# Two residual blocks mixing state-space, recurrent, window, delta-rule and memory branches

A Trainium2 kernel in Tile, and a series of changes to it. Each change is traced through the code, then its result is given.

The kernel keeps 256 tokens of width 1024 in the SBUF tile X and runs two blocks of projections, token mixers and residual adds over it. Activations and weights are split into a high and a low F32R part, and `mm3` forms each product of a large projection with three matmuls into PSUM. These projections use the four `pp` banks, and the mixers use the four `pm` banks. `Weave` interleaves the mixers, written as generators, with the main program, so it fixes the order in which the code writes tensor instructions. Large buffers share the single-slot tags b0 to b9, and the framework adds the waits for data and for slots.

## The inputs

The reference program's inputs, by name, type and shape:

~~~text
x: float32 [1, 256, 1024]
mix_pre_norm: float32 [1, 1024]
mix_post_norm: float32 [1, 1024]
w_in: float32 [1, 1024, 6672]
ssm_conv_w: float32 [1, 4, 1536]
ssm_conv_b: float32 [1, 1536]
ssm_dt_bias: float32 [1, 16]
ssm_a_log: float32 [1, 16]
ssm_d: float32 [1, 16]
ssm_norm: float32 [1, 1024]
w_proj_ssm: float32 [1, 1024, 1024]
lru_conv_w: float32 [1, 4, 1024]
lru_conv_b: float32 [1, 1024]
lru_wr: float32 [1, 16, 64, 64]
lru_br: float32 [1, 16, 64]
lru_wi: float32 [1, 16, 64, 64]
lru_bi: float32 [1, 16, 64]
lru_lambda: float32 [1, 1024]
w_proj_lru: float32 [1, 1024, 1024]
gate_b: float32 [1, 2, 1024]
w_out: float32 [1, 1024, 1024]
ffn_pre_norm: float32 [1, 1024]
ffn_post_norm: float32 [1, 1024]
w_ffn_up: float32 [1, 1024, 6144]
ffn_conv_w: float32 [1, 3, 6144]
ffn_conv_b: float32 [1, 6144]
w_ffn_down: float32 [1, 3072, 1024]
mem_2: float32 [1, 256, 1024]
norm_pre_2: float32 [1, 1024]
norm_post_2: float32 [1, 1024]
norm_mem_2: float32 [1, 1024]
w_in_2: float32 [1, 1024, 9992]
conv_w_2: float32 [1, 4, 1536]
a_log_2: float32 [1, 4]
dt_bias_2: float32 [1, 4]
dn_norm_2: float32 [1, 128]
gm_norm_2: float32 [1, 512]
spatial_w_2: float32 [1, 4, 128, 128]
spatial_b_2: float32 [1, 4, 128]
sinks_2: float32 [1, 8]
w_mem_kv_2: float32 [1, 1024, 1024]
w_up_2: float32 [1, 4, 512, 1024]
w_out_2: float32 [1, 1024, 1024]
~~~

## The kernel

This version passes the check below. Parts that the changes do not touch are left out, as marked.

~~~python
from contextlib import ExitStack
import concourse.bass as bass
import concourse.tile as tile
from concourse import mybir
from concourse._compat import with_exitstack
from concourse.masks import make_identity
F32 = mybir.dt.float32
F32R = mybir.dt.float32r
AF = mybir.ActivationFunctionType
ALU = mybir.AluOpType
AX = mybir.AxisListType
P = 128
S = 256
D = 1024
NT = D // P
HW = 1024
EPS = 1e-6
NEG = -float(2.0**100)
NTP = 5
COLS = (
    ("mix_pre_norm", 8),
    ("ssm_conv_w", 48),
# ... lines 23 to 39 left out
COL = {}
NCOL = 0
# ... lines 42 to 44 left out
ROWS = (
# ... lines 46 to 52 left out
ROW = {}
NROW = 0
# ... lines 55 to 57 left out
class Weights:
    def __init__(self, tc, pool, chunks, raw_bufs, bufs):
        self.tc, self.nc, self.pool = tc, tc.nc, pool
        self.halves = [c[h] for c in chunks for h in range(2)]
        self.raw_bufs, self.bufs = raw_bufs, bufs
        self.nd = self.ns = self.i = 0
        self.raw, self.hl = {}, {}
        self.behind = None
        self.first = False
    def load(self, n):
        n = min(n, len(self.halves))
        while self.nd < n:
            j = self.nd
            raw = self.pool.tile([P, HW], F32, tag="wraw", name=f"wraw{j}", bufs=self.raw_bufs)
# ... lines 72 to 84 left out
    def _split(self, n):
        nc = self.nc
        n = min(n, len(self.halves))
        while self.ns < n:
# ... lines 89 to 91 left out
            hi = self.pool.tile([P, HW], F32R, tag="whi", name=f"whi{j}", bufs=self.bufs)
            lo = self.pool.tile([P, HW], F32R, tag="wlo", name=f"wlo{j}", bufs=self.bufs)
# ... lines 94 to 107 left out
class Weave:
    def __init__(self, per_tick):
        self.tick, self.per_tick = 0, per_tick
        self.sides, self.events = {}, {}
    def event(self, name):
        self.events[name] = self.tick
    def add(self, name, gen):
        self.sides[name] = [gen, 0]
    def ready(self, w):
        if isinstance(w, tuple):
            return w[0] in self.events and self.tick >= self.events[w[0]] + w[1]
        return self.tick >= w
# ... lines 120 to 127 left out
    def join(self, name):
        while name in self.sides:
            w = self.sides[name][1]
            assert not isinstance(w, tuple) or w[0] in self.events, (name, w)
            self.step(name)
    def run(self, main):
        for w in main:
            if w is not None:
                self.join(w)
                continue
            self.tick += 1
            n = 0
            for name in list(self.sides):
                if n < self.per_tick and name in self.sides and self.ready(self.sides[name][1]):
                    self.step(name)
                    n += 1
@with_exitstack
def two_blocks_kernel(
    ctx: ExitStack,
    tc: tile.TileContext,
    x: bass.AP,
    mem: bass.AP,
    memT: bass.AP,
    pcol: bass.AP,
    prow: bass.AP,
    wsm: bass.AP,
    lruw: bass.AP,
    wsT: bass.AP,
    lvl: bass.AP,
    post: bass.AP,
    gbias: bass.AP,
    w_in: bass.AP,
    w_pa: bass.AP,
    w_pb: bass.AP,
    w_o: bass.AP,
    w_mk: bass.AP,
    w_mv: bass.AP,
    w_fu: bass.AP,
    w_fd: bass.AP,
    w_in2: bass.AP,
# ... lines 168 to 170 left out
):
    nc = tc.nc
    cp = ctx.enter_context(tc.tile_pool(name="cp", bufs=1))
    wp = ctx.enter_context(tc.tile_pool(name="wp", bufs=1))
    big = ctx.enter_context(tc.tile_pool(name="big", bufs=1))
    tp = ctx.enter_context(tc.tile_pool(name="tp", bufs=2))
    sm = ctx.enter_context(tc.tile_pool(name="sm", bufs=2))
    pp = ctx.enter_context(tc.tile_pool(name="pp", bufs=4, space=bass.MemoryType.PSUM))
    pm = ctx.enter_context(tc.tile_pool(name="pm", bufs=4, space=bass.MemoryType.PSUM))
    dp = ctx.enter_context(tc.tile_pool(name="dp", bufs=1, space=bass.MemoryType.DRAM))
    def bank(name):
        return pm.tile([P, 512], F32, tag="pm", name=name)
    def pbank(name):
        return pp.tile([P, 512], F32, tag="pp", name=name)
    def act8(tag, name, dt=F32, n=NT):
        return big.tile([P, n, S], dt, tag=tag, name=name)
    def tmp(name, n=512, tag="t", bufs=NTP):
        return tp.tile([P, n], F32, tag=tag, bufs=bufs, name=name)
    def v2(ap):
        return ap.rearrange("p (j t) -> p j t", j=2)
    def v4(ap):
        return ap.rearrange("p (h c) -> p h c", h=4)
    chunks = (
# ... lines 194 to 206 left out
    W = Weights(tc, wp, chunks, 3, 5)
    X = big.tile([P, 2, D], F32, tag="X", name="X")
    nc.sync.dma_start(X[:, 0, :], x[0:P, :])
    nc.scalar.dma_start(X[:, 1, :], x[P : 2 * P, :])
    pc = cp.tile([P, NCOL], F32, name="pc")
    nc.sync.dma_start(pc, pcol)
    W.load(2)
    wsmall = cp.tile([P, 8, 24], F32, name="wsmall")
    nc.sync.dma_start(wsmall, wsm.rearrange("p (k c) -> p k c", k=8))
    W.load(3)
    pr = cp.tile([P, NROW], F32, name="pr")
    nc.sync.dma_start(pr, prow)
    def col(name, i):
        c = COL[name] + i
        return pc[:, c : c + 1]
    def row(name):
        r = ROW[name]
        return pr[:, r : r + dict(ROWS)[name]]
    ident = cp.tile([P, P], F32, name="ident")
    ident2r = cp.tile([P, 2 * P], F32R, name="ident2r")
    identr = ident2r[:, 0:P]
    one = cp.tile([P, P], F32, name="one1")
    triu = cp.tile([P, P], F32, name="triu")
    low2r = cp.tile([P, 2 * P], F32R, name="low2r")
    sel16 = cp.tile([P, 16], F32R, name="sel16")
    sel4 = cp.tile([P, 4], F32R, name="sel4")
    swmr = cp.tile([P, 3 * P], F32R, name="swmr")
    eps1 = cp.tile([P, 1], F32, name="eps1")
    epsq = cp.tile([P, 1], F32, name="epsq")
    warm = cp.tile([P, 1], F32, name="warm")
    def constants():
        nc.vector.memset(eps1, EPS)
        nc.vector.memset(epsq, EPS * 128.0)
        nc.scalar.sqrt(warm, eps1)
        make_identity(nc, ident)
        nc.gpsimd.memset(one, 1.0)
        nc.gpsimd.affine_select(
            out=triu, in_=one, compare_op=ALU.is_ge, fill=0.0, base=0,
            pattern=[[1, P]], channel_multiplier=-1,
        )
        tril = tmp("tril", P)
        nc.gpsimd.affine_select(
            out=tril, in_=one, compare_op=ALU.is_ge, fill=0.0, base=0,
            pattern=[[-1, P]], channel_multiplier=1,
        )
        for i in range(2):
            nc.vector.tensor_copy(ident2r[:, i * P : (i + 1) * P], ident)
        for sel, n in ((sel16, 16), (sel4, 4)):
            nc.vector.tensor_tensor(out=sel, in0=ident[:, 0:n], in1=ident[:, n : 2 * n],
                                    op=ALU.add)
        for i in range(2):
            nc.vector.tensor_scalar(low2r[:, i * P : (i + 1) * P], triu, -NEG, NEG,
                                    op0=ALU.mult, op1=ALU.add)
        for i in (0, 2):
            nc.vector.tensor_scalar(swmr[:, i * P : (i + 1) * P], tril, -NEG, NEG,
                                    op0=ALU.mult, op1=ALU.add)
        nc.vector.tensor_scalar(swmr[:, P : 2 * P], tril, NEG, None, op0=ALU.mult)
    def split(hi, lo, src):
        i = nc.scalar.copy(hi, src)
        nc.vector.tensor_tensor(out=lo, in0=src, in1=hi.bitcast(F32), op=ALU.subtract)
        return i
    def small_w(c0, n, nm):
        a = cp.tile([P, 16 * n + P], F32R, name=f"{nm}a")
        nc.gpsimd.memset(a[:, 16 * n : 16 * n + P].bitcast(F32), 0.0)
        v = a[:, 0 : 16 * n].rearrange("p (k c) -> p k c", k=8)
        split(v[:, :, 0:n], v[:, :, n : 2 * n], wsmall[:, :, c0 : c0 + n])
        return a
    def small_proj(o, hh, hl, a, n, nm):
        pf = bank(f"{nm}f")
        for k in range(8):
            w = a[:, 2 * n * k : 2 * n * k + P]
            nc.tensor.matmul(pf[:, 0:S], w, hh[:, k, :], start=k == 0, stop=False)
            nc.tensor.matmul(pf[:, 0:S], w, hl[:, k, :], start=False, stop=k == 7)
            if k == 3:
                yield 1
        f = sm.tile([P, S], F32, tag="spf", name=f"{nm}_f", bufs=1)
# ... lines 283 to 285 left out
        for tt in range(2):
            nc.tensor.transpose(ps[:, tt * P : (tt + 1) * P], f[:, tt * P : (tt + 1) * P],
                                ident)
        nc.vector.tensor_reduce(
            o, ps[:, 0:S].rearrange("p (t c) -> p t c", t=2)[:, :, 0 : 2 * n].rearrange(
                "p t (a c) -> p t c a", a=2), axis=AX.X, op=ALU.add)
    def rows(o, src, nm, wait):
        n = src.shape[2]
        cat = sm.tile([P, 2, P], F32R, tag="cat", name=f"{nm}_cat", bufs=1)
        nc.gpsimd.memset(cat.bitcast(F32), 0.0)
        split(cat[:, :, 0:n], cat[:, :, n : 2 * n], src)
        yield wait
        pT = bank(nm)
        for tt in range(2):
            nc.tensor.transpose(pT[:, tt * P : (tt + 1) * P], cat[:, tt].bitcast(F32), ident)
        w = o.shape[1] - S
        nc.vector.tensor_copy(o[:, w : w + S], pT[:, 0:S])
        if w:
            nc.vector.tensor_copy(o[:, 0:P], pT[:, P:S])
    def softplus(o, v, n, nm):
        ab = sm.tile([P, n], F32, tag="spa", name=f"{nm}_ab", bufs=1)
        nc.vector.tensor_scalar(ab, v, -1.0, None, op0=ALU.mult)
        nc.vector.tensor_tensor(out=ab, in0=ab, in1=v, op=ALU.max)
        e = sm.tile([P, n], F32, tag="spe", name=f"{nm}_e", bufs=1)
        nc.scalar.activation(e, ab, AF.Exp, scale=-1.0)
        den = sm.tile([P, n], F32, tag="spd", name=f"{nm}_den", bufs=1)
# ... lines 312 to 314 left out
        s2 = sm.tile([P, n], F32, tag="sps", name=f"{nm}_s2", bufs=1)
        nc.vector.tensor_tensor(out=s2, in0=e, in1=e, op=ALU.mult)
        q = sm.tile([P, n], F32, tag="spq", name=f"{nm}_q", bufs=1)
# ... lines 318 to 323 left out
    def mm3(o, wh, wl, xh, xl, first, last):
        nc.tensor.matmul(o, wh, xh, start=first, stop=False)
        nc.tensor.matmul(o, wh, xl, start=False, stop=False)
        nc.tensor.matmul(o, wl, xh, start=False, stop=last)
    def proj_fm(name, xh, xl, kouter=False):
        wh, wl = W.next()
        if kouter:
# ... lines 331 to 347 left out
        return ps, v2(b)
    def proj_tm(name, xk, nchunk, done, halve=False, before=None):
        w2 = (512, S if halve else 512)
        ps = [[(c0, pbank(f"{name}_{tt}{c0}")) for c0 in range(0, 512, w2[tt])]
              for tt in range(2)]
        for c in range(nchunk):
# ... lines 354 to 356 left out
            for tt in range(2):
                t = slice(tt * P, (tt + 1) * P)
                for c0, b in ps[tt]:
# ... lines 360 to 369 left out
                    yield
    def rstd(o, ss, scale):
        nc.vector.tensor_tensor(out=o, in0=ss[:, 0:1], in1=ss[:, 1:2], op=ALU.add)
        i = nc.scalar.activation(o, o, AF.Sqrt, bias=eps1, scale=scale)
        nc.vector.reciprocal(o, o)
        return i
    def norm_tm(h, src, nm, whole=False):
        ss = sm.tile([P, 2], F32, tag="nss", name=f"{nm}_ss", bufs=4)
        r = sm.tile([P, 1], F32, tag="nr", name=f"{nm}_r", bufs=4)
        if whole:
            nc.scalar.activation(h, src, AF.Square, accum_out=ss[:, 0:1])
            a = nc.scalar.activation(r, ss[:, 0:1], AF.Sqrt, bias=eps1, scale=1.0 / D)
            nc.vector.reciprocal(r, r)
        else:
            sq = tmp(f"{nm}_sq0")
            nc.scalar.activation(sq, src[:, 0:512], AF.Square, accum_out=ss[:, 0:1])
            sq = tmp(f"{nm}_sq1")
            nc.vector.scalar_tensor_tensor(
                sq, in0=src[:, 512:1024], scalar=1.0, in1=src[:, 512:1024], op0=ALU.mult,
                op1=ALU.mult, accum_out=ss[:, 1:2])
            a = rstd(r, ss, 1.0 / D)
        for g in range(2):
            q = slice(g * 512, (g + 1) * 512)
            b = nc.vector.tensor_scalar(h[:, q], src[:, q], r, None, op0=ALU.mult)
        return a, b
    def to_fm(h, hh, hl, wname, nm, wait, each=None):
        banks = [bank(f"{nm}_t{b}") for b in range(4)]
        for tt in range(2):
            for b in range(4):
                for j in range(2):
                    k = 2 * b + j
                    nc.tensor.transpose(banks[b][:, j * S + tt * P : j * S + (tt + 1) * P],
                                        h[:, tt, k * P : (k + 1) * P], ident)
            if tt == 0:
                yield wait
        with tc.high_priority():
            for b in range(4):
                two = [(2 * b + j, banks[b][:, j * S : (j + 1) * S]) for j in range(2)]
                for k, ps in two:
                    nc.scalar.activation(hh[:, k, :], ps, AF.Identity, scale=col(wname, k))
                for k, ps in two:
                    nc.vector.scalar_tensor_tensor(
                        hl[:, k, :], in0=ps, scalar=col(wname, k),
                        in1=hh[:, k, :].bitcast(F32), op0=ALU.mult, op1=ALU.subtract)
                if each:
                    each(b)
    def out_proj(nm, xk, nchunk, i, then, last, before=None):
        wrow = big.tile([P, D], F32, tag="wrow", name=f"{nm}_wrow")
        with tc.issue_after(W.loaded.ins):
            nc.sync.dma_start(wrow, post[i])
        O = big.tile([P, 2, D], F32, tag="b0", name=f"{nm}_O")
        ss = sm.tile([P, 2, 3], F32, tag="oss", name=f"{nm}_oss", bufs=1)
        with tc.issue_after(last.ins):
            nc.scalar.sqrt(warm, eps1)
        for g in range(2):
            def done(tt, c0, ps):
# ... lines 426 to 433 left out
                if q.stop == D:
                    r = sm.tile([P, 1], F32, tag="nr", name=f"{nm}_or{tt}", bufs=4)
# ... lines 436 to 440 left out
    def add_residual(tt, O, r):
        for g in range(2):
            q = slice(g * 512, (g + 1) * 512)
            nc.vector.scalar_tensor_tensor(
                X[:, tt, q], in0=O[:, tt, q], scalar=r, in1=X[:, tt, q],
                op0=ALU.mult, op1=ALU.add)
    def rowbc(o, hi, lo, i):
        nc.tensor.matmul(o, hi[:, i : i + 1].to_broadcast([P, P]), identr,
                         start=True, stop=False)
        nc.tensor.matmul(o, lo[:, i : i + 1].to_broadcast([P, P]), identr,
                         start=False, stop=True)
# ... lines 452 to 463 left out
    HH = act8("HH", "HH1", F32R)
    HL = act8("HL", "HL1", F32R)
    wv = Weave(1)
    lamc = COL["lru_lambda"]
    nlam = cp.tile([P, 8], F32, name="nlam")
    sp8 = cp.tile([P, 8], F32, name="sp8")
    nsp8 = cp.tile([P, 8], F32, name="nsp8")
    lw = big.tile([P, 2, 8, P], F32, tag="lw", name="lw")
    dtab, baab = [], []
    ea = sm.tile([P, 16], F32, name="ea", bufs=1)
    ea2 = sm.tile([P, 4], F32, name="ea2", bufs=1)
    dt = sm.tile([P, 2, 16], F32, name="dt", bufs=1)
    cs = sm.tile([P, 48], F32, name="cs", bufs=1)
    csT = sm.tile([P, 384], F32R, name="csT", bufs=1)
    ncs = sm.tile([P, 32], F32, name="ncs", bufs=1)
    ncb = sm.tile([P, 16], F32, name="ncb", bufs=1)
    def side_dt():
# ... lines 481 to 487 left out
        adt = sm.tile([P, 2, 16], F32, name="adt", bufs=1)
# ... lines 489 to 504 left out
    bBC = big.tile([P, 2048], F32, tag="b9", name="bBC")
    BC = bBC[:, 0:1024].rearrange("p (k t) -> p k t", k=4)
    CB = bBC[:, 1024 : 1024 + 768].rearrange("p (g l) -> p g l", g=2)
    XS = act8("b0", "XS")
    XD = big.tile([P, 2, D], F32, tag="b1", name="XD")
    def side_ssd():
        yield ("bc", 9)
        for g in range(2):
            pb = bank(f"pcb{g}")
            Bg = BC[:, g, :]
            Cg = BC[:, 2 + g, :]
            nc.tensor.matmul(pb[:, 128:384], Bg[:, 0:128], Cg, start=True, stop=True)
            nc.tensor.matmul(pb[:, 0:128], Bg[:, 128:256], Cg[:, 128:256],
                             start=True, stop=True)
            nc.vector.tensor_copy(CB[:, g, :], pb[:, 0:384])
            yield 1
        yield ("dt", 2)
        Ms = {}
        def decay(h):
            pe = bank(f"pe{h}")
            nc.tensor.matmul(pe[:, 0:384], sel16[:, h : h + 1].to_broadcast([P, P]), csT,
                             start=True, stop=False)
            nc.tensor.matmul(pe[:, 0:256], identr, low2r, start=False, stop=True)
            M = tmp(f"M{h}", 384, tag="pt", bufs=4)
            nc.scalar.activation(
                M[:, 0:128], pe[:, 0:128], AF.Exp, bias=ncs[:, 16 + h : 17 + h])
            nc.scalar.activation(M[:, 128:256], pe[:, 128:256], AF.Exp, bias=ncs[:, h : h + 1])
            nc.scalar.activation(M[:, 256:384], pe[:, 256:384], AF.Exp, bias=ncb[:, h : h + 1])
            nc.vector.tensor_tensor(out=M, in0=M, in1=CB[:, h // 8, :], op=ALU.mult)
            Ms[h] = M
        def heads(t):
            py = bank(f"py{t}")
            Mh = [Ms.pop(2 * t + j) for j in range(2)]
            for tt in range(2):
                for j in range(2):
                    c = slice(64 * (2 * t + j), 64 * (2 * t + j) + 64)
                    nc.tensor.matmul(
                        py[64 * j : 64 * j + 64, P * tt : S], XD[:, tt, c],
                        Mh[j][:, 128:384] if tt == 0 else Mh[j][:, 0:128],
                        start=tt == 0, stop=tt == 1)
            nc.vector.scalar_tensor_tensor(
                XS[:, t, :], in0=XS[:, t, :], scalar=col("ssm_d", t), in1=py[:, 0:S],
                op0=ALU.mult, op1=ALU.add)
        for h in range(-4, 18):
            if h < 0:
                p = h + 4
                yield (f"xs{p}", 7)
                pt = bank(f"pxt{p}")
                for tt in range(2):
                    for i in range(2):
                        nc.tensor.transpose(
                            pt[:, tt * S + i * P : tt * S + (i + 1) * P],
                            XS[:, 2 * p + i, tt * P : (tt + 1) * P], ident)
                for tt in range(2):
                    nc.vector.tensor_tensor(
                        out=XD[:, tt, p * S : (p + 1) * S].rearrange("p (h d) -> p h d", d=64),
                        in0=pt[:, tt * S : (tt + 1) * S].rearrange("p (h d) -> p h d", d=64),
                        in1=dt[:, tt, 4 * p : 4 * p + 4].unsqueeze(2).to_broadcast([P, 4, 64]),
                        op=ALU.mult)
                if p == 3:
# ... lines 565 to 568 left out
            if h >= 2 and h % 2 == 1:
                heads((h - 3) // 2)
            yield 1
        wv.event("ssd")
    XC = act8("b3", "XC")
    RB = act8("b6", "RB")
    IB = act8("b7", "IB")
    GY = act8("b8", "GY")
    LA = act8("b5", "LA")
    yb = {}
    def side_lru():
        yield ("ssd", 0)
        W.first = True
        for i in range(8):
            yield (f"lx{i // 2}", 5)
# ... lines 584 to 622 left out
        YBH = act8("b6", "YBH", F32R)
        YBL = act8("b7", "YBL", F32R)
# ... lines 625 to 629 left out
    def side_gn():
        yield ("ssd", 0)
        yield ("z", 0)
        SZ = ya["sz"]
# ... lines 634 to 650 left out
        r = sm.tile([P, 4], F32, name="gnr", bufs=1)
        nc.scalar.activation(r, pg[:, 0:4], AF.Sqrt, bias=eps1, scale=1.0 / 512)
        nc.vector.reciprocal(r, r)
        rh = sm.tile([P, 4], F32R, name="gnrh", bufs=1)
        rl = sm.tile([P, 4], F32R, name="gnrl", bufs=1)
# ... lines 656 to 660 left out
        YAH = act8("b4", "YAH", F32R)
        YAL = act8("b2", "YAL", F32R)
        for i in range(8):
            g = i // 4
            nc.vector.scalar_tensor_tensor(
                XS[:, i, :], in0=XS[:, i, :], scalar=col("ssm_norm", i),
                in1=r[:, g * S : (g + 1) * S], op0=ALU.mult, op1=ALU.mult)
            if i % 2 == 1:
# ... lines 669 to 672 left out
    def side_mem():
        yield ("pa", 0)
        MEM = big.tile([P, 2, D], F32, tag="b1", name="MEM")
        for tt in range(2):
            nc.sync.dma_start(MEM[:, tt, :], mem[tt * P : (tt + 1) * P, :])
        MT = act8("b0", "MT")
        for g in range(2):
            nc.sync.dma_start(MT[:, 4 * g : 4 * g + 4, :],
                              memT[g].rearrange("p (k t) -> p k t", k=4))
        yield 2
        EH = act8("b4", "EH", F32R)
        EL = act8("b5", "EL", F32R)
        rm = sm.tile([P, 2], F32, name="rm", bufs=1)
        for tt in range(2):
            nc.scalar.activation(MEM[:, tt, :], MEM[:, tt, :], AF.Square,
                                 accum_out=rm[:, tt : tt + 1])
        nc.scalar.activation(rm, rm, AF.Sqrt, bias=eps1, scale=1.0 / D)
        nc.vector.reciprocal(rm, rm)
        yield 8
        ps = bank("prm")
        for tt in range(2):
            nc.tensor.matmul(ps[:, tt * P : (tt + 1) * P], rm[:, tt : tt + 1].to_broadcast([P, P]),
                             ident, start=True, stop=True)
        rmb = MEM[:, 0, 0:S]
        nc.scalar.copy(rmb, ps[:, 0:S])
        for k in range(8):
            w = col("norm_mem_2", k)
            if k % 2 == 0:
                q = slice(k, k + 2)
                nc.gpsimd.tensor_tensor(out=MT[:, q, :], in0=MT[:, q, :],
                                        in1=rmb.unsqueeze(1).to_broadcast([P, 2, S]), op=ALU.mult)
            nc.scalar.activation(EH[:, k, :], MT[:, k, :], AF.Identity, scale=w)
            nc.vector.scalar_tensor_tensor(
                EL[:, k, :], in0=MT[:, k, :], scalar=w, in1=EH[:, k, :].bitcast(F32),
                op0=ALU.mult, op1=ALU.subtract)
        em["h"], em["l"] = EH, EL
    def side_next(nm, O, hh, hl, wname):
        yield (f"{nm}0", 6)
        yield from to_fm(O[0], hh, hl, wname, nm, (f"{nm}1", 6))
    class Merged:
        def __init__(self, src, hi, lo, nm):
            self.src, self.hi, self.lo, self.nm = src, hi, lo, nm
        def ready(self, tt, c):
            wv.add(f"{self.nm}_{c}{tt}", self.turn(tt, c))
        def turn(self, tt, c):
            yield 3
            b = bank(f"{self.nm}b{tt}{c}")
            for k in range(4):
                f = (4 * c + k) * P
                nc.tensor.transpose(b[:, k * P : (k + 1) * P], self.src[:, tt, f : f + P], ident)
            o = (slice(None), slice(4 * c, 4 * c + 4), slice(tt * P, (tt + 1) * P))
            with tc.high_priority():
# ... lines 725 to 727 left out
        def join(self, c):
            for tt in range(2):
                yield f"{self.nm}_{c}{tt}"
        def out(self, nm, i, then):
            yield from out_proj(
                nm, lambda k: (self.hi[:, k, :], self.lo[:, k, :]), 2, i, then, self.last,
                lambda c: self.join(c))
    def residual(nm, hold):
        def then(tt, O, r):
            add_residual(tt, O, r)
            W.behind = norm_tm(O[:, tt, :], X[:, tt, :], f"{nm}{tt}")
            hold[:] = [O]
            wv.event(f"{nm}{tt}")
        return then
    def block1(HH, HL):
# ... lines 743 to 754 left out
        SZ = ya["sz"] = act8("b2", "SZ")
# ... lines 756 to 766 left out
        for p in range(4):
            _, b = yield from proj_fm(f"ly{p}", HH, HL)
            nc.scalar.copy(GY[:, 2 * p : 2 * p + 2, :], b)
            if p == 3:
                gb = big.tile([P, 2 * D], F32, tag="lw", name="gb")
# ... lines 772 to 775 left out
        G = [big.tile([P, 2, D], F32, tag=("b1", "b9")[n], name=f"G{n}") for n in range(2)]
# ... lines 777 to 779 left out
            def gate(tt, _, ps):
                g = G[n][:, tt, q]
                nc.vector.tensor_tensor(out=g, in0=ps, in1=gb[:, 512 * i : 512 * i + 512],
                                        op=ALU.add)
                if i == 3:
                    nc.scalar.activation(g, g, AF.Sigmoid)
# ... lines 786 to 790 left out
        MG = big.tile([P, 2, D], F32, tag="b3", name="MG")
# ... lines 792 to 800 left out
        M = Merged(MG, act8("b8", "MH", F32R), act8("b2", "ML", F32R), "m1")
        for c in range(2):
            q = slice(512 * c, 512 * c + 512)
            def done(tt, _, ps):
                g = G[1][:, tt, q]
                nc.vector.tensor_tensor(out=g, in0=ps, in1=g, op=ALU.mult)
                nc.vector.tensor_tensor(out=MG[:, tt, q], in0=MG[:, tt, q], in1=g, op=ALU.add)
                M.ready(tt, c)
            yield from proj_tm(f"pb{c}", lambda k: (yb["h"][:, k, :], yb["l"][:, k, :]), 2, done)
        yield from M.join(0)
        O = []
        HH = act8("HH", "HH2", F32R)
        HL = act8("HL", "HL2", F32R)
# ... lines 814 to 816 left out
        bKV.append(big.tile([P, 2, 1024], F32, tag="lw", name="bKV"))
        MK = bKV[0][:, 0].rearrange("p (k t) -> p k t", k=4)
# ... lines 819 to 823 left out
        FH = [act8(f"b{(3, 6, 7)[i]}", f"FH{i}", F32R) for i in range(3)]
        FL = [act8(f"b{(9, 1, 8)[i]}", f"FL{i}", F32R) for i in range(3)]
# ... lines 826 to 841 left out
        O = []
        HH = act8("HH", "HH3", F32R)
        HL = act8("HL", "HL3", F32R)
# ... lines 845 to 847 left out
        MV = bKV[0][:, 1].rearrange("p (t c) -> p t c", t=2)
# ... lines 849 to 852 left out
    def bc4(ap):
        return ap.unsqueeze(2).to_broadcast([P, 4, P])
    def per4(ap):
        return ap.unsqueeze(1).to_broadcast([P, 4, P])
    def block2(HH, HL, MK, MV):
        lws = big.tile([P, 16, P], F32, tag="b8", name="lws")
# ... lines 859 to 862 left out
        bGS = big.tile([P, 2, 4, S], F32, tag="b0", name="bGS")
        bXV = big.tile([P, 2, 4, S], F32, tag="b2", name="bXV")
        KQ = big.tile([P, 4, 2, S], F32, tag="b3", name="KQ")
        bXY = big.tile([P, 4, 4, P], F32, tag="b4", name="bXY")
        bLA = big.tile([P, 4, 4, P], F32, tag="b5", name="bLA")
        bVO = big.tile([P, 2, 4, S], F32, tag="b6", name="bVO")
        bM = big.tile([P, 2048], F32, tag="b7", name="bM")
        bZ = big.tile([P, 2, 4, S], F32, tag="b9", name="bZ")
        bZ3 = big.tile([P, 4, S], F32, tag="wrow", name="bZ3")
# ... lines 872 to 875 left out
        GU = bGS[:, 0]
        SQ = bGS[:, 1]
        XQ = bXV[:, 0]
        GV = bXV[:, 1].rearrange("p (t a) c -> p t (a c)", t=2)
        VF = bVO[:, 0]
        VT = [v4(bVO[:, 1].rearrange("p h t -> p (h t)")[:, tt * 512 : (tt + 1) * 512])
              for tt in range(2)]
        OT = bVO[:, 0].rearrange("p (c h) (i t) -> p c (h i) t", c=2, i=2)
        QE = v4(bM[:, 0:512])
        KD = v4(bM[:, 512:1024])
        SKV = v2(bM[:, 1024:1536])
        SV = v2(bM[:, 1536:1792])
        Z = [bXV[:, 1], bZ[:, 0], bZ[:, 1], bZ3]
        EE = [bLA[:, 2], bLA[:, 3]]
        LT = [bLA[:, 0], bLA[:, 1]]
        XI = [bXY[:, 0], bXY[:, 1]]
        YI = [bXY[:, 2], bXY[:, 3]]
        ba = sm.tile([P, 2, 8], F32, name="ba", bufs=1)
        beta = sm.tile([P, 2, 4], F32, name="beta", bufs=1)
        gg = sm.tile([P, 2, 4], F32, name="gg", bufs=1)
        gc = sm.tile([P, 12], F32, name="gc", bufs=1)
        kds = sm.tile([P, 4], F32, name="kds", bufs=1)
        e1 = sm.tile([P, 4], F32, name="e1", bufs=1)
        neg1 = sm.tile([P, 4], F32, name="neg1", bufs=1)
        rn = sm.tile([P, 2, 2, 4], F32, name="rn", bufs=1)
        wk = sm.tile([P, 2, 4], F32, name="wk", bufs=1)
        def side_decay():
# ... lines 903 to 914 left out
            pgc = bank("pgc")
            nc.tensor.matmul(pgc[:, 0:8], triu, ggf, start=True, stop=True)
            nc.tensor.matmul(pgc[:, 8:12], one, gg[:, 0, :], start=True, stop=True)
            nc.vector.tensor_copy(gc, pgc[:, 0:12])
            gcT = sm.tile([P, S], F32R, name="gcT", bufs=1)
            ngc = sm.tile([P, 8], F32, name="ngc", bufs=1)
            nc.vector.tensor_scalar(ngc, gc[:, 0:8], -1.0, None, op0=ALU.mult)
            nc.vector.tensor_tensor(out=kds, in0=gc[:, 8:12], in1=gc[:, 0:4], op=ALU.subtract)
            nc.scalar.activation(kds, kds, AF.Exp)
            nc.scalar.activation(e1, gc[:, 4:8], AF.Exp)
            nc.vector.tensor_scalar(neg1, e1, -1.0, None, op0=ALU.mult)
            yield from rows(gcT, gc[:, 0:8].rearrange("p (c h) -> p c h", c=2), "pgT", 9)
            yield 2
            for c in range(2):
                pe = bank(f"pdE{c}")
                nc.tensor.matmul(v4(pe), identr, low2r[:, 0:P].unsqueeze(1).to_broadcast(
                    [P, 4, P]), start=True, stop=False)
                for h in range(4):
                    nc.tensor.matmul(pe[:, h * P : (h + 1) * P],
                                     sel4[:, h : h + 1].to_broadcast([P, P]),
                                     gcT[:, c * P : (c + 1) * P], start=False, stop=h == 3)
                for h in range(4):
                    nc.scalar.activation(EE[c][:, h, :], pe[:, h * P : (h + 1) * P], AF.Exp,
                                         bias=ngc[:, 4 * c + h : 4 * c + h + 1])
                yield 1
        sqs = {}
        def diagonal():
            LA8 = bLA[:, 0:2].rearrange("p c h l -> p (c h) l")
            XI8 = bXY[:, 0:2].rearrange("p c h l -> p (c h) l")
            dl = dp.tile([8, 4, 32, 32], F32, name="dl")
            dx = dp.tile([8, 4, 32, 32], F32, name="dx")
            lb = bXY[:, 2:4].rearrange("p a h (b l) -> p (a h b) l", l=32)
            xb = bM[:, 0:256].rearrange("p (i k) -> p i k", k=8)
            ta = bM[:, 256:512].rearrange("p (i k) -> p i k", k=8)
            eng = nc.gpsimd
            for b in range(4):
                r = slice(32 * b, 32 * b + 32)
                eng.dma_start(dl[:, b].rearrange("c s l -> s c l"), LA8[r, :, r])
            eng.memset(XI8, 0.0)
            eng.memset(xb, 0.0)
            for g in range(4):
                q = slice(32 * g, 32 * g + 32)
                eng.affine_select(out=xb[q], in_=xb[q], compare_op=ALU.not_equal, fill=1.0,
                                  base=-8 * g, pattern=[[1, 32], [-1, 8]],
                                  channel_multiplier=0)
                eng.dma_start(lb[q], dl.rearrange("c b s l -> (c b) s l"))
            for j in range(31):
                n = 31 - j
                t = ta[:, 0:n, :]
                eng.tensor_tensor(
                    out=t, in0=xb[:, j : j + 1, :].to_broadcast([P, n, 8]),
                    in1=lb[:, j, j + 1 : 32].unsqueeze(2).to_broadcast([P, n, 8]),
                    op=ALU.mult)
                eng.tensor_tensor(out=xb[:, j + 1 : 32, :], in0=xb[:, j + 1 : 32, :], in1=t,
                                  op=ALU.subtract)
            for g in range(4):
                eng.dma_start(
                    dx[:, :, :, 8 * g : 8 * g + 8].rearrange("c b i k -> (c b) i k"),
                    xb[32 * g : 32 * g + 32])
            for b in range(4):
                r = slice(32 * b, 32 * b + 32)
                eng.dma_start(XI8[r, :, r], dx[:, b].rearrange("c i k -> i c k"))
        def side_delta():
            for a in range(2):
                yield (f"dn{a}1", 10)
                pss = bank(f"pss{a}")
                for h in range(4):
                    nc.tensor.matmul(pss[32 * h : 32 * h + 32, 0:S], one[:, 0:32],
                                     sqs[a, h // 2][:, h % 2, :], start=True, stop=True,
                                     tile_position=(0, 32 * h))
                f = sm.tile([P, S], F32, tag="spf", name=f"ss{a}", bufs=1)
                nc.vector.tensor_copy(f, pss[:, 0:S])
                yield 3
                pst = bank(f"psst{a}")
                for tt in range(2):
                    t = slice(tt * P, (tt + 1) * P)
                    nc.tensor.transpose(pst[:, t], f[:, t], ident)
                nc.vector.tensor_copy(
                    rn[:, a], pst[:, 0:S].rearrange("p (t h c) -> p t h c", t=2, c=32)[:, :, :, 0])
            sk, rq = rn[:, 0], rn[:, 1]
            nc.scalar.activation(sk, sk, AF.Sqrt, bias=eps1)
            nc.scalar.activation(rq, rq, AF.Sqrt, bias=epsq, scale=128.0)
            nc.vector.reciprocal(rq, rq)
            nc.vector.reciprocal(wk, sk)
            nc.vector.tensor_tensor(out=wk, in0=wk, in1=wk, op=ALU.mult)
            nc.vector.tensor_tensor(out=wk, in0=wk, in1=beta, op=ALU.mult)
            pk = bank("pkd")
            for h in range(4):
                nc.tensor.transpose(pk[:, h * P : (h + 1) * P], KQ[:, h, 0, 0:P], ident)
            nc.vector.tensor_tensor(out=KD, in0=v4(pk), in1=bc4(kds), op=ALU.mult)
            yield ("dn21", 7)
            for tt in range(2):
# ... lines 1007 to 1013 left out
            for c in range(2):
                t = slice(c * P, (c + 1) * P)
                for p in range(2):
                    pk = bank(f"pkk{c}{p}")
                    for j in range(2):
                        h = 2 * p + j
                        nc.tensor.matmul(pk[:, j * S : (j + 1) * S], KQ[:, h, 0, t],
                                         KQ[:, h, :, t], start=True, stop=True)
                    for j in range(2):
                        h = 2 * p + j
                        nc.vector.scalar_tensor_tensor(
                            LT[c][:, h, :], in0=pk[:, j * S : j * S + P],
                            scalar=wk[:, c, h : h + 1], in1=EE[c][:, h, :],
                            op0=ALU.mult, op1=ALU.mult)
                    e = EE[c][:, 2 * p : 2 * p + 2, :]
                    nc.vector.tensor_tensor(out=e, in0=v2(pk)[:, :, P:S], in1=e, op=ALU.mult)
                    yield 1
            diagonal()
            yield 44
            def even(ap, l):
                return ap.rearrange("p (b a i) -> p b a i", a=2, i=1 << l)[:, :, 0, :]
            def even4(ap, l):
                return ap.rearrange("p h (b a i) -> p h b a i", a=2, i=1 << l)[:, :, :, 0, :]
            Ts = [None, None]
            for l in range(5, 7):
                for c in range(2):
                    pt = bank(f"pit{l}{c}")
                    k, m = (slice(0, P),) * 2 if l < 6 else (slice(0, 64), slice(64, P))
                    for h in range(4):
                        nc.tensor.matmul(pt[m, h * 64 : (h + 1) * 64], LT[c][k, h, m],
                                         even(XI[c][k, h, :], l), start=True, stop=True)
                    Ts[c] = tmp(f"T{l}{c}", S, tag="T", bufs=2)
                    nc.vector.tensor_tensor(
                        out=v4(Ts[c][m]), in0=v4(pt[m, 0:S]),
# ... lines 1048 to 1054 left out
                for c in range(2):
                    px = bank(f"pix{l}{c}")
                    for h in range(4):
                        T = Ts[c][:, h * 64 : (h + 1) * 64]
# ... lines 1059 to 1073 left out
            def solve(c):
                ps = bank(f"pvn{c}")
                for h in range(4):
                    nc.tensor.matmul(ps[:, h * P : (h + 1) * P], YI[c][:, h, :], VT[c][:, h, :],
                                     start=True, stop=True)
                nc.vector.tensor_tensor(out=VT[c], in0=v4(ps), in1=bc4(wk[:, c, :]),
                                        op=ALU.mult)
            oss = sm.tile([P, 2, 4], F32, name="oss2", bufs=1)
            def squares(c):
                sq = v4(tmp(f"osq{c}"))
                nc.scalar.square(sq, OT[:, c, :, :])
                nc.vector.tensor_reduce(oss[:, c, :], sq, axis=AX.X, op=ALU.add)
# ... lines 1086 to 1131 left out
        def side_spatial():
            yield ("gv", 0)
            for tt in range(2):
                gss = sm.tile([P, 2], F32, tag="gss", name=f"gss{tt}")
# ... lines 1136 to 1139 left out
                r = sm.tile([P, 1], F32, tag="gr", name=f"gr{tt}")
# ... lines 1141 to 1160 left out
        def side_window():
# ... lines 1162 to 1180 left out
            def soft(hd, ps):
                mx = sm.tile([P, 2], F32, tag="smx", name=f"smx{hd}")
# ... lines 1183 to 1187 left out
                PB = tmp(f"PB{hd}", 384, tag="pt", bufs=4)
                su = sm.tile([P, 4], F32, tag="ssu", name=f"ssu{hd}")
# ... lines 1190 to 1202 left out
            def turn(hd):
                PB = PBs.pop(hd)
# ... lines 1205 to 1208 left out
                PT = tmp(f"PT{hd}", 384, tag="pt", bufs=4)
                nc.scalar.copy(PT, pt[:, 0:384])
                PTs[hd] = PT
            def values(t):
                po = bank(f"pso{t}")
                PT = [PTs.pop(t + 4 * j) for j in range(2)]
# ... lines 1215 to 1234 left out
        def side_memory():
# ... lines 1236 to 1238 left out
            def scores(h):
# ... lines 1240 to 1244 left out
                mx = sm.tile([P, 2], F32, tag="xmx", name=f"xmx{h}")
                nc.vector.tensor_reduce(mx, v2(ps), axis=AX.X, op=ALU.max)
                nc.vector.tensor_scalar(mx, mx, -xsc, None, op0=ALU.mult)
                PB = v2(tmp(f"XPB{h}", tag="pt", bufs=4))
                su = sm.tile([P, 2], F32, tag="xsu", name=f"xsu{h}")
# ... lines 1250 to 1258 left out
            def turn(h):
                PB = PBs.pop(h)
# ... lines 1261 to 1265 left out
                PT = v2(tmp(f"XPT{h}", tag="pt", bufs=4))
                nc.scalar.copy(PT, v2(pt))
                PTs[h] = PT
            def values(h):
                PT = PTs.pop(h)
                po = bank(f"pxo{h}")
                for m in range(2):
                    nc.tensor.matmul(po[:, 0:S], MV[:, m, h * P : (h + 1) * P], PT[:, m, :],
                                     start=m == 0, stop=m == 1)
                nc.vector.tensor_copy(XQ[:, h, :], po[:, 0:S])
# ... lines 1276 to 1287 left out
        def side_branch(n, ev):
            yield (ev, 0)
            yield (f"z{n}", 0)
            y = big.tile([P, 2, 4, S], F32R, tag=("b4", "b5", "lw")[n - 1],
# ... lines 1292 to 1296 left out
        def branch0():
            nc.scalar.activation(Z[0], Z[0], AF.Silu)
            yield 2
            y = big.tile([P, 2, 4, S], F32R, tag="b5", name="yhl0")
# ... lines 1301 to 1367 left out
        for n in order:
            if n == 0:
                wv.add("y0", branch0())
            G2 = big.tile([P, 2, D], F32, tag="b1", name=f"G2{n}")
# ... lines 1372 to 1376 left out
            if n == 3:
                yield "decay"
                yield "delta"
                MG = big.tile([P, 2, D], F32, tag="b3", name="MG2")
# ... lines 1381 to 1391 left out
            if n == order[-1]:
                M = Merged(MG, act8("HH", "MH2", F32R), act8("HL", "ML2", F32R), "m2")
# ... lines 1394 to 1408 left out
        def store(tt, O, r):
            for g in range(2):
                q = slice(g * 512, (g + 1) * 512)
                nc.vector.scalar_tensor_tensor(
                    X[:, tt, q], in0=O[:, tt, q], scalar=r, in1=X[:, tt, q],
                    op0=ALU.mult, op1=ALU.add)
                nc.sync.dma_start(out[tt * P : (tt + 1) * P, q], X[:, tt, q])
        yield from M.out("o2", 2, store)
    bKV = []
    def program():
        h0 = big.tile([P, 2, D], F32, tag="b2", name="h0")
        with tc.manual_schedule(engines={nc.scalar.engine, nc.vector.engine}):
            constants()
            for tt in range(2):
                norm_tm(h0[:, tt, :], X[:, tt, :], f"n1{tt}", True)
            W.split(1)
            for _ in to_fm(h0, HH, HL, "mix_pre_norm", "n1", 0,
                           lambda b: W.split((1, 2, 2, 4)[b])):
                pass
            dtab.append(small_w(0, 16, "wdt"))
            baab.append(small_w(16, 8, "wba"))
            nc.scalar.activation(ea, row("ssm_a_log"), AF.Exp)
            nc.scalar.activation(ea2, row("a_log_2"), AF.Exp)
            nc.vector.tensor_scalar(nlam, pc[:, lamc : lamc + 8], -1.0, None, op0=ALU.mult)
        yield from block1(HH, HL)
    with tc.manual_schedule(engines={nc.tensor.engine}):
# ... lines 1435 to 1437 left out
        wv.add("lru", side_lru())
        wv.add("mem", side_mem())
        wv.run(program())
    assert not wv.sides
_ARGS = (
    "x", "mem", "memT", "pcol", "prow", "wsm", "lruw", "wsT", "lvl", "post", "gbias", "w_in", "w_pa", "w_pb",
    "w_o", "w_mk", "w_mv", "w_fu", "w_fd", "w_in2", "w_up2", "w_o2",
)
def _layout(inp):
    import numpy as np
    def a(name):
        return np.asarray(inp[name])
    def tiles(w, width=256):
        k, n = w.shape
        kt = HW // width
        v = w.reshape(k // (2 * kt * P), 2, kt, P, n // width, width)
        return np.ascontiguousarray(v.transpose(4, 0, 1, 3, 2, 5)).reshape(-1, 2, P, HW)
    def cols(v):
        return v.reshape(-1, P).T
    d = {"x": a("x")[0], "mem": a("mem_2")[0]}
    d["memT"] = d["mem"].T.reshape(2, 4, P, S).transpose(0, 2, 1, 3).reshape(2, P, 4 * S)
    d["post"] = np.stack([
        np.broadcast_to(a(n)[0][None, :], (P, D))
        for n in ("mix_post_norm", "ffn_post_norm", "norm_post_2")])
    d["gbias"] = np.broadcast_to(a("gate_b")[0].reshape(1, 2 * D), (P, 2 * D))
    parts = []
    for name, n in COLS:
        v = a(name)[0]
        if name == "ssm_d":
            v = np.repeat(v, 64)
        c = cols(np.ascontiguousarray(v).reshape(-1))
        assert c.shape == (P, n), (name, c.shape)
        parts.append(c)
    d["pcol"] = np.ascontiguousarray(np.concatenate(parts, axis=1))
    rows = np.concatenate([a(name)[0].reshape(-1) for name, _ in ROWS])
    d["prow"] = np.ascontiguousarray(np.broadcast_to(rows[None, :], (P, NROW)))
    w = a("w_in")[0]
# ... lines 1475 to 1494 left out
    heads = [0, 4, 1, 5, 2, 6, 3, 7]
    def perm(m, axis):
        shape = m.shape[:axis] + (8, 64) + m.shape[axis + 1 :]
        return np.take(m.reshape(shape), heads, axis=axis).reshape(m.shape)
# ... lines 1499 to 1530 left out
def kernel(**inputs):
# ... lines 1532 to 1537 left out
    for name in _ARGS:
        v = lay[name]
        arrays[f"in_{name}_dram"] = v
        args.append(nc.dram_tensor(
            f"in_{name}_dram", v.shape, mybir.dt.from_np(v.dtype), kind="ExternalInput").ap())
    args.append(nc.dram_tensor("out_0_dram", (S, D), F32, kind="ExternalOutput").ap())
# ... lines 1544 to 1548 left out
~~~

## The check

Each version is built for the chip and then run in the instruction-level simulator with its race detector on. The run must end, and the outputs must be finite and agree with the reference within bounds. A version can fail by a data race (a PSUM bank conflict among them), a semaphore race, a deadlock, NaN or inf, wrong values, a read of memory that it has not written, or a refusal by the build. The simulator fills memory that was never written with NaN and refuses most reads of bytes that still belong to an earlier tile. Tile gives a tile its slot at its first write; tiles of one tag take their slots in the order in which the code first writes them, while other ready work may be reordered; a deadlock over slots is found when the kernel is built.

## Change 1, to the kernel above

This one passes the check and is taken as given; a later change starts from it.

~~~diff
--- before.py
+++ after.py
@@ -682,29 +682,10 @@
         yield 2
         EH = act8("b4", "EH", F32R)
         EL = act8("b5", "EL", F32R)
-        rm = sm.tile([P, 2], F32, name="rm", bufs=1)
         for tt in range(2):
-            nc.scalar.activation(MEM[:, tt, :], MEM[:, tt, :], AF.Square,
-                                 accum_out=rm[:, tt : tt + 1])
-        nc.scalar.activation(rm, rm, AF.Sqrt, bias=eps1, scale=1.0 / D)
-        nc.vector.reciprocal(rm, rm)
-        yield 8
-        ps = bank("prm")
-        for tt in range(2):
-            nc.tensor.matmul(ps[:, tt * P : (tt + 1) * P], rm[:, tt : tt + 1].to_broadcast([P, P]),
-                             ident, start=True, stop=True)
-        rmb = MEM[:, 0, 0:S]
-        nc.scalar.copy(rmb, ps[:, 0:S])
-        for k in range(8):
-            w = col("norm_mem_2", k)
-            if k % 2 == 0:
-                q = slice(k, k + 2)
-                nc.gpsimd.tensor_tensor(out=MT[:, q, :], in0=MT[:, q, :],
-                                        in1=rmb.unsqueeze(1).to_broadcast([P, 2, S]), op=ALU.mult)
-            nc.scalar.activation(EH[:, k, :], MT[:, k, :], AF.Identity, scale=w)
-            nc.vector.scalar_tensor_tensor(
-                EL[:, k, :], in0=MT[:, k, :], scalar=w, in1=EH[:, k, :].bitcast(F32),
-                op0=ALU.mult, op1=ALU.subtract)
+            norm_tm(MEM[:, tt, :], MEM[:, tt, :], f"mem{tt}")
+        yield 10
+        yield from to_fm(MEM, EH, EL, "norm_mem_2", "mem", 1)
         em["h"], em["l"] = EH, EL
     def side_next(nm, O, hh, hl, wname):
         yield (f"{nm}0", 6)
~~~

## Change 2, on top of change 1

~~~diff
--- before.py
+++ after.py
@@ -147,7 +147,6 @@
     tc: tile.TileContext,
     x: bass.AP,
     mem: bass.AP,
-    memT: bass.AP,
     pcol: bass.AP,
     prow: bass.AP,
     wsm: bass.AP,
@@ -675,10 +674,6 @@
         MEM = big.tile([P, 2, D], F32, tag="b1", name="MEM")
         for tt in range(2):
             nc.sync.dma_start(MEM[:, tt, :], mem[tt * P : (tt + 1) * P, :])
-        MT = act8("b0", "MT")
-        for g in range(2):
-            nc.sync.dma_start(MT[:, 4 * g : 4 * g + 4, :],
-                              memT[g].rearrange("p (k t) -> p k t", k=4))
         yield 2
         EH = act8("b4", "EH", F32R)
         EL = act8("b5", "EL", F32R)
@@ -1421,7 +1416,7 @@
         wv.run(program())
     assert not wv.sides
 _ARGS = (
-    "x", "mem", "memT", "pcol", "prow", "wsm", "lruw", "wsT", "lvl", "post", "gbias", "w_in", "w_pa", "w_pb",
+    "x", "mem", "pcol", "prow", "wsm", "lruw", "wsT", "lvl", "post", "gbias", "w_in", "w_pa", "w_pb",
     "w_o", "w_mk", "w_mv", "w_fu", "w_fd", "w_in2", "w_up2", "w_o2",
 )
 def _layout(inp):
@@ -1436,7 +1431,6 @@
     def cols(v):
         return v.reshape(-1, P).T
     d = {"x": a("x")[0], "mem": a("mem_2")[0]}
-    d["memT"] = d["mem"].T.reshape(2, 4, P, S).transpose(0, 2, 1, 3).reshape(2, P, 4 * S)
     d["post"] = np.stack([
         np.broadcast_to(a(n)[0][None, :], (P, D))
         for n in ("mix_post_norm", "ffn_post_norm", "norm_post_2")])
~~~

This change removes the memT input, its host layout and the loads that filled MT in the b0 slot. Two things are to be checked: whether the kernel signature, _ARGS and the arrays from _layout still agree in name and order, and whether nothing still reads MT or depends on its turn in b0 between XS and the next O.

`for name in _ARGS:` takes `lay[name]` and appends one DRAM tensor per name, and `out_0_dram` is appended after the loop, so position decides which parameter an array reaches. The diff removes "memT" from third place in `_ARGS`, `memT: bass.AP` from third place among the arrays of the signature, and `d["memT"]` from `_layout`. Both lists now begin `x`, `mem`, `pcol`, `prow` and keep their later order. The one line that read the parameter, `memT[g].rearrange(...)`, leaves with it, so names and order agree.

In the version it starts from, `to_fm(MEM, EH, EL, "norm_mem_2", "mem", 1)` makes EH and EL from MEM, and MT has two loads and no reader. Tag b0 has one slot. Without MT, the O of `out_proj`, `tag="b0"`, follows XS, and its first write waits for the last access to XS through the slot itself. Only MT's two loads and their waits disappear. The deleted lines hold no `yield`, no bank and no tensor instruction, so the weave and the PSUM order are unchanged.

Verdict: it passes the check.

Result: the version passed the check.

## Change 3, to the kernel above

~~~diff
--- before.py
+++ after.py
@@ -566,8 +566,8 @@
                 continue
             if h < 16:
                 decay(h)
-            if h >= 2 and h % 2 == 1:
-                heads((h - 3) // 2)
+            if h >= 4 and h % 2 == 0:
+                heads((h - 4) // 2)
             yield 1
         wv.event("ssd")
     XC = act8("b3", "XC")
@@ -927,8 +927,6 @@
             yield 2
             for c in range(2):
                 pe = bank(f"pdE{c}")
-                nc.tensor.matmul(v4(pe), identr, low2r[:, 0:P].unsqueeze(1).to_broadcast(
-                    [P, 4, P]), start=True, stop=False)
                 for h in range(4):
                     nc.tensor.matmul(pe[:, h * P : (h + 1) * P],
                                      sel4[:, h : h + 1].to_broadcast([P, P]),
~~~

This change moves each heads call to a later, even step of the unchanged loop and removes the low2r matmul that opened each pdE bank. Two things are to be checked: whether heads still runs for all eight values of t before the ssd event, and whether each pe in side_decay begins with cleared accumulation and EE[c] is zero at every non-causal entry.

The loop is still `range(-4, 18)`, so h ends at 17. The new test `h >= 4 and h % 2 == 0` admits 4, 6, 8, 10, 12, 14 and 16, and `heads((h - 4) // 2)` gets t = 0 to 6. The value t = 7 needs h = 18. No `heads` call reads M14 and M15, and `XS[:, 7, :]` lacks its update when `wv.event("ssd")` is reached. That is a wrong value, but it raises nothing while the kernel runs.

In `side_decay` the removed matmul was the only one on `pdE{c}` with `start=True`. The four `sel4` matmuls that remain all carry `start=False`. The `pm` tag recycles four banks, and earlier matmuls left written-bits set there. By the Trainium skill's PSUM page, a matmul without the first flag adds onto the data where the bit is set. The first `sel4` matmul on `pdE{c}` therefore reads bytes of the bank's earlier tile, which the simulator refuses. This stops the run before the outputs are compared. A chip would add stale data, and without low2r no printed line would zero the non-causal entries of EE[c].

Verdict: it reads memory that it has not written, or goes out of bounds.

Result: the version read memory that it had not written, or went out of bounds.

~~~text
RuntimeError: Attempt to read data for psum tensor pdE0_5937 (id: 153) accessed memory that's potentially conflicting with
  - pss1_5836 (line 182, id: 148)
~~~

## Change 4, to the kernel above

~~~diff
--- before.py
+++ after.py
@@ -284,11 +284,11 @@
         yield 5
         ps = bank(f"{nm}t")
         for tt in range(2):
-            nc.tensor.transpose(ps[:, tt * P : (tt + 1) * P], f[:, tt * P : (tt + 1) * P],
-                                ident)
+            nc.tensor.transpose(ps[:, tt * P : tt * P + 96], f[0:96, tt * P : (tt + 1) * P],
+                                ident[0:96, 0:96])
         nc.vector.tensor_reduce(
-            o, ps[:, 0:S].rearrange("p (t c) -> p t c", t=2)[:, :, 0 : 2 * n].rearrange(
-                "p t (a c) -> p t c a", a=2), axis=AX.X, op=ALU.add)
+            o, ps[:, 0:S].rearrange("p (t g c) -> p t c g", t=2, c=16)[:, :, 0:n, 0:6],
+            axis=AX.X, op=ALU.add)
     def rows(o, src, nm, wait):
         n = src.shape[2]
         cat = sm.tile([P, 2, P], F32R, tag="cat", name=f"{nm}_cat", bufs=1)
@@ -520,12 +520,12 @@
             yield 1
         yield ("dt", 2)
         Ms = {}
+        MB = big.tile([P, 5, 384], F32, tag="b4", name="MB")
         def decay(h):
             pe = bank(f"pe{h}")
             nc.tensor.matmul(pe[:, 0:384], sel16[:, h : h + 1].to_broadcast([P, P]), csT,
-                             start=True, stop=False)
-            nc.tensor.matmul(pe[:, 0:256], identr, low2r, start=False, stop=True)
-            M = tmp(f"M{h}", 384, tag="pt", bufs=4)
+                             start=True, stop=True)
+            M = MB[:, h % 5, :]
             nc.scalar.activation(
                 M[:, 0:128], pe[:, 0:128], AF.Exp, bias=ncs[:, 16 + h : 17 + h])
             nc.scalar.activation(M[:, 128:256], pe[:, 128:256], AF.Exp, bias=ncs[:, h : h + 1])
~~~

This change makes small_proj transpose 96 rows and sum six groups of sixteen columns, drops decay's low2r matmul, and keeps M in a b4 tile MB. Two things are to be checked: whether the summed groups hold exactly the high and low partial products for both n=16 and n=8, and whether M[:, 0:256] is zero at every non-causal entry when heads reads it.

`small_w` stores 2n columns per k, n high and then n low. `w = a[:, 2 * n * k : 2 * n * k + P]` always passes 128 columns, so only rows 0 to 2n-1 of pf pair chunk k's weights with `hh[:, k, :]`; later rows use the weights of k+1 and beyond. For n=16, groups 0 and 1 are the wanted parts and groups 2 to 5 are foreign. For n=8, `0:n` drops the low half of each group of sixteen, and groups 1 to 5 are foreign. The sums are wrong but finite, so they raise nothing where they are formed.

In `decay`, low2r added NEG = -2^100 wherever triu is 0, and exp turned that into 0. Now pe holds only head h's csT row in every partition. CB is copied unmasked from pb, and `heads` reads M directly, so no line zeroes an entry.

At partition s and column l < s the exponent is the decay between the two tokens with its sign turned, summed over up to 127 steps. Past about 88.7 an fp32 exponential is inf. Where a sum passes that, the `AF.Exp` activations on pe write inf before any output exists.

Verdict: it produces NaN or inf.

Result: the version produced NaN or inf.

~~~text
NonfiniteError: dt.float32@pe2_1082_set:[[512, 128], [1, 128]]_acted has 173 nonfinite elements, 1.055908203125%
~~~

## Change 5, on top of change 2

~~~diff
--- before.py
+++ after.py
@@ -519,12 +519,12 @@
             yield 1
         yield ("dt", 2)
         Ms = {}
+        MB = big.tile([P, 5, 384], F32, tag="b4", name="MB")
         def decay(h):
             pe = bank(f"pe{h}")
             nc.tensor.matmul(pe[:, 0:384], sel16[:, h : h + 1].to_broadcast([P, P]), csT,
-                             start=True, stop=False)
-            nc.tensor.matmul(pe[:, 0:256], identr, low2r, start=False, stop=True)
-            M = tmp(f"M{h}", 384, tag="pt", bufs=4)
+                             start=True, stop=True)
+            M = MB[:, h % 5, :]
             nc.scalar.activation(
                 M[:, 0:128], pe[:, 0:128], AF.Exp, bias=ncs[:, 16 + h : 17 + h])
             nc.scalar.activation(M[:, 128:256], pe[:, 128:256], AF.Exp, bias=ncs[:, h : h + 1])
@@ -952,21 +952,18 @@
                 eng.dma_start(XI8[r, :, r], dx[:, b].rearrange("c i k -> i c k"))
         def side_delta():
             for a in range(2):
-                yield (f"dn{a}1", 10)
-                pss = bank(f"pss{a}")
-                for h in range(4):
-                    nc.tensor.matmul(pss[32 * h : 32 * h + 32, 0:S], one[:, 0:32],
-                                     sqs[a, h // 2][:, h % 2, :], start=True, stop=True,
-                                     tile_position=(0, 32 * h))
-                f = sm.tile([P, S], F32, tag="spf", name=f"ss{a}", bufs=1)
-                nc.vector.tensor_copy(f, pss[:, 0:S])
-                yield 3
-                pst = bank(f"psst{a}")
-                for tt in range(2):
-                    t = slice(tt * P, (tt + 1) * P)
-                    nc.tensor.transpose(pst[:, t], f[:, t], ident)
-                nc.vector.tensor_copy(
-                    rn[:, a], pst[:, 0:S].rearrange("p (t h c) -> p t h c", t=2, c=32)[:, :, :, 0])
+                for p in range(2):
+                    yield (f"dn{a}{p}", 10)
+                    sq = sqs[a, p]
+                    pss = bank(f"pss{a}{p}")
+                    for j in range(2):
+                        for tt in range(2):
+                            i = 2 * j + tt
+                            nc.tensor.matmul(pss[:, i : i + 1], sq[:, j, tt * P : (tt + 1) * P],
+                                             one[:, 0:1], start=True, stop=True)
+                    nc.vector.tensor_copy(
+                        rn[:, a, :, 2 * p : 2 * p + 2],
+                        pss[:, 0:4].rearrange("p (j t) -> p t j", j=2))
             sk, rq = rn[:, 0], rn[:, 1]
             nc.scalar.activation(sk, sk, AF.Sqrt, bias=eps1)
             nc.scalar.activation(rq, rq, AF.Sqrt, bias=epsq, scale=128.0)
@@ -1005,7 +1002,7 @@
                     nc.vector.tensor_tensor(out=e, in0=v2(pk)[:, :, P:S], in1=e, op=ALU.mult)
                     yield 1
             diagonal()
-            yield 44
+            yield 30
             def even(ap, l):
                 return ap.rearrange("p (b a i) -> p b a i", a=2, i=1 << l)[:, :, 0, :]
             def even4(ap, l):
~~~

This change drops decay's low2r matmul, moves M into a b4 tile MB, computes the norms in side_delta by one-column matmuls, and shortens the wait after diagonal. Two things are to be checked: whether M[:, 0:256] is zero at every non-causal entry when heads reads it, and whether pss{a}{p} sums a written sqs[a, p] and reaches rn in token-half and head order.

In the version it starts from, `decay` adds `identr` times low2r to `pe[:, 0:256]`, which is 0 where triu is 1 and NEG = -2^100 elsewhere, and exp makes those entries 0. Now a single `start=True, stop=True` matmul fills pe with head h's csT row. The multiply by CB masks nothing, because CB is the plain product of Bg and Cg copied from pb, and `heads` reads M next. The five MB blocks are safe: block h % 5 is rewritten at step h+5, after its reader. The entries with column l below partition s stay. Their exponent is a decay with its sign turned, accumulated over up to 127 tokens. Above about 88.7 fp32 exp gives inf, and the `AF.Exp` activations on pe write it.

In `side_delta` the wait `(f"dn{a}{p}", 10)` and the lookup `sqs[a, p]` carry the same indices. Column i = 2j+tt of pss sums the 128 partitions for head 2p+j and token half tt. `"p (j t) -> p t j"` delivers that to `rn[:, a, :, 2 * p : 2 * p + 2]` in the right order. The lines that post these events and write sqs are left out, but this place belongs to block2, after block1's inf.

Verdict: it produces NaN or inf.

Result: the version produced NaN or inf.

~~~text
NonfiniteError: dt.float32@pe6_1187_set:[[512, 128], [1, 128]]_acted has 665 nonfinite elements, 4.058837890625%
~~~
